# A change to a kernel

A Trainium2 kernel in raw Bass. Each change is traced through the code before it is run; then its result is given, and at the end why.

## The inputs

From the reference program:

~~~python
D_MODEL = 1024
BATCH = 1
SEQ = 4096
DEPTH = 1
DEC_BATCH = 8
DEC_SEQ = 16
PAST_LEN = 1024
CHUNK = 64
SSD_WIDTH = D_MODEL // 2
SSD_HEAD_DIM = 64
SSD_HEADS = SSD_WIDTH // SSD_HEAD_DIM
SSD_GROUPS = 2
SSD_HEADS_PER_GROUP = SSD_HEADS // SSD_GROUPS
SSD_STATE = 128
CONV_WIDTH = 4
CONV_DIM = SSD_WIDTH + 2 * SSD_GROUPS * SSD_STATE
GMLP_WIDTH = D_MODEL - SSD_WIDTH
GMLP_GROUPS = 8
GMLP_GROUP_DIM = GMLP_WIDTH // GMLP_GROUPS
GMLP_CHUNK = 128
IN_PROJ = SSD_WIDTH + CONV_DIM + SSD_HEADS + 2 * GMLP_WIDTH
N_EXPERT_GROUPS = 4
EXPERTS_PER_GROUP = 8
N_EXPERTS = N_EXPERT_GROUPS * EXPERTS_PER_GROUP
TOP_K_IN_GROUP = 2
D_EXPERT = 256
MOE_BLOCK = 128
EPS = 1e-6
kernel_name = "hybrid_ssd_gmlp_hmoe_stream_step"
~~~

The reference program's inputs, by name, type and shape:

~~~text
x_prompt: float32 [1, 4096, 1024]
x_sample: float32 [8, 16, 1024]
cache_conv: float32 [1, 8, 3, 1024]
state_ssm: float32 [1, 8, 8, 64, 128]
norm1_g: float32 [1, 1024]
w_in: float32 [1, 1024, 2568]
conv_w: float32 [1, 4, 1024]
conv_b: float32 [1, 1024]
dt_bias: float32 [1, 8]
a_log: float32 [1, 8]
d_skip: float32 [1, 8]
ssm_norm_g: float32 [1, 512]
ln_v_g: float32 [1, 512]
ln_v_b: float32 [1, 512]
w_spatial: float32 [1, 8, 128, 128]
b_spatial: float32 [1, 8, 128]
w_out: float32 [1, 1024, 1024]
norm2_g: float32 [1, 1024]
w_router_group: float32 [1, 1024, 4]
b_router_group: float32 [1, 4]
w_router_expert: float32 [1, 1024, 32]
b_router_expert: float32 [1, 32]
w_gate: float32 [1, 32, 1024, 256]
w_up: float32 [1, 32, 1024, 256]
w_down: float32 [1, 32, 256, 1024]
final_norm_g: float32 [1024]
~~~

## The kernel

This version passes the check below. Parts that the changes do not touch are left out, as marked.

~~~python
from contextlib import ExitStack
import concourse.bass as bass
from concourse import mybir
F32 = mybir.dt.float32
I32 = mybir.dt.int32
U32 = mybir.dt.uint32
ALU = mybir.AluOpType
ACT = mybir.ActivationFunctionType
AX = mybir.AxisListType
P = 128
D = 1024
KD = D // P
SEQ = 4096
NP = SEQ // P
NT = NP + 1
T = NT * P
SB, SL = 8, 16
H, HD = 8, 64
G, N = 2, 128
W = H * HD
CD = W + 2 * G * N
CB = CD // P
CW = 4
INP = W + CD + H + 2 * W
COL_Z, COL_X, COL_DT, COL_GU, COL_GV = 0, W, W + CD, W + CD + H, W + CD + H + W
NG, EG = 4, 8
NE = NG * EG
DE = 256
NR = NG + NE
R_G1, R_CBIAS, R_CW = 0, KD, KD + CB
R_BSP = R_CW + CW * CB
# ... lines 32 to 38 stand in the diff
BIG = 1e30
class Steps:
    def __init__(self, eng, sem, fence=lambda n, k: None):
        self.eng, self.sem, self.base, self.n, self.fence = eng, sem, 0, 0, fence
    def inc(self, ins):
        self.n += 1
        ins.then_inc(self.sem, 1)
# ... lines 46 to 52 left out
        self.before, self.per_turn = self.base + self.n, per_turn
# ... lines 54 to 58 left out
def after(eng, sem, n):
    if isinstance(n, int) and n <= 0:
        return
    eng.wait_ge(sem, n)
DVE_TURN, POOL_TURN = 102, 32
def build(nc, x_prompt, x_sample, cache_conv, state_ssm, norm1_g, w_in, conv_w, conv_b, dt_bias, a_log,
# ... lines 65 to 68 left out
    with ctx:
        def sb(name, shape, dt=F32):
            return ctx.enter_context(nc.sbuf_tensor(name, shape, dt))
        def ps(name, shape):
            return ctx.enter_context(nc.psum_tensor(name, shape, F32))
        def sem(name):
            return ctx.enter_context(nc.semaphore(name))
        x2_d = nc.dram_tensor("x2_rows", [T, D], F32).ap()
# ... lines 77 to 86 stand in the diff
        tri_s = sb("tri_s", [P, P])
        blk_s = sb("blk_s", [P, P])
# ... lines 89 to 94 left out
        g2_b = sb("g2_b", [P, D])
        lng_b = sb("lng_b", [P, W])
        lnb_b = sb("lnb_b", [P, W])
        small_b = sb("small_b", [P, 3 * H])
        dtb_b, alog_b, dsk_b = (small_b[:, k * H:(k + 1) * H] for k in range(3))
        aneg_b = sb("aneg_b", [P, H])
        rb_b = sb("rb_b", [P, NR])
        wr_sb = sb("wr_sb", [P, KD, NR])
        wsT = sb("wsT", [P, H, P])
        slot_zero = sb("slot_zero", [P, NE * T // P // 8], I32)
        cols = sb("cols", [P, NROW])
        x_in = [sb(f"x_in{u}", [P, D]) for u in range(2)]
# ... lines 107 to 110 left out
        xc = sb("xc", [P, CB, P])
# ... lines 112 to 115 left out
        gv = sb("gv", [P, W])
# ... lines 117 to 119 left out
        xw = sb("xw", [P, W])
        state = sb("state", [P, W])
        yb = sb("yb", [P, W])
        tmp = sb("tmp", [P, W])
# ... lines 124 to 126 left out
        rows = h2[0:NROW, 0:P]
# ... lines 128 to 153 left out
        tcol = sb("tcol", [P, 5])
# ... lines 155 to 158 left out
        PB = [ps(f"PB{u}", [P, 512]) for u in range(2)]
        TB = [ps(f"TB{u}", [P, 4, P]) for u in range(2)]
        SS = ps("SS", [P, 2, 512])
        YB = ps("YB", [P, 512])
        MB = ps("MB", [P, 512])
        dt_p, acs_p, tot_p = MB[:, 0:H], MB[:, H:2 * H], MB[:, 2 * H:3 * H]
# ... lines 165 to 167 left out
        names = """consts w_scaled eout_a cols_full cols_out ws_full ws_out
# ... lines 169 to 179 left out
            tab_cols tab_rows tab_half fenced tables gx_T gx_out0 gx_out1 gu_full silu_out hb_ready hbT_full hbT_out dn_full dn_out0 dn_out1
            fin_add fin_idx fin_sq fin_r fin_out""".split()
# ... lines 182 to 201 stand in the diff
        x2_tiles = x2_d.rearrange("(t p) d -> t p d", p=P)
# ... lines 203 to 213 left out
        def take(n):
            used[0] += n
            assert used[0] <= ARENA, used[0]
            return arena[:, used[0] - n:used[0]]
        CMW = SB * (P + SL)
        st_old = take(SB * W).rearrange("p (q b n) -> p q b n", q=SB, b=4)
        st_T = take(SB * W).rearrange("p (q w) -> p q w", q=SB)
        cmask = take(G * CMW).rearrange("p (g w) -> p g w", g=G)
        bmask = take(G * SB * N).rearrange("p (g q n) -> p g q n", g=G, q=SB)
        wsT_s = take(H * P).rearrange("p (h t) -> p h t", h=H)
        ws_nat = take(H * P).rearrange("p (h t) -> p h t", h=H)
        xT_s = take(CB * SB * (SL + CW - 1)).rearrange("p (b q l) -> p b q l", b=CB, q=SB)
        cache_sb = take(CD)
        adt_e = take(W)
# ... lines 228 to 234 stand in the diff
        FB = 4
        y_row = [[take(D) for _ in range(2)] for _ in range(FB)]
# ... lines 237 to 240 left out
        fidx = [take(2).bitcast(I32) for _ in range(FB)]
        wts = [take(2) for _ in range(FB)]
        def half(b):
            return slice(4 * b, 4 * b + 4)
        def flat(ap):
            return ap.rearrange("p a b -> p (a b)")
# ... lines 247 to 254 left out
        def over_tiles(eng, turn, steps=None, per_turn=0):
# ... lines 256 to 269 left out
        def transpose8(pe, src, waits, done):
            for b in range(2):
                for sm, n in waits(b):
                    after(pe, s[sm], n)
                for k in range(4):
                    mm = nc.tensor.transpose(TB[b][:, k, :], src(4 * b + k), ident[:])
                mm.then_inc(s[done], 1)
        def block_of(t):
            return lambda c: t[:, c * P:(c + 1) * P]
        def project(pe, u, out, col, n, done, waits):
            for sm, v in waits:
                pe.wait_ge(s[sm], v)
            for k in range(KD):
                mm = nc.tensor.matmul(out, hT[u][:, k, :], w_in_sb[:, k, col:col + n], start=k == 0, stop=k == KD - 1)
            mm.then_inc(s[done], 1)
        def pe_turn(pe, tn):
# ... lines 286 to 362 left out
            if tn.next2:
                pe.wait_ge(s["x_scaled"], i + 3)
# ... lines 365 to 368 left out
            transpose8(pe, block_of(ycat),
                       lambda b: [("xT_out", 2 * i + 5 + b) if tn.next2 else ("xb_out", 2 * i + 1 + b)], "ycT_full")
            if tn.next:
# ... lines 372 to 378 stand in the diff
                else:
                    pe.wait_ge(*((s["ycat_hi"], i + 1) if b == 0 else (s["x2_half"], 2 * i)))
# ... lines 381 to 384 left out
        def pe_router(pe, i):
            pe.wait_ge(s["h2T_out"], 2 * i)
            pe.wait_ge(*((s["rank_read"], NP) if isinstance(i, int) and i == NT else (s["cb_read"], i + 1)))
# ... lines 388 to 390 left out
        def pe_rank(pe, i, after_decay=False):
            pe.wait_ge(s["pick_ready"], i)
            if after_decay:
                pe.wait_ge(s["smp_dec_out"], 1)
# ... lines 395 to 410 stand in the diff
                    mm = nc.tensor.transpose(TB[q % 2][:, k, :], st_old[:, q, k, :], ident[:])
                mm.then_inc(s["smp_st_T"], 1)
        def pe_sample_states(pe):
            pe.wait_ge(s["smp_masks"], 3)
            pe.wait_ge(s["smp_st_out"], SB)
# ... lines 416 to 421 left out
            pe.wait_ge(s["lg_read"], NP)
# ... lines 423 to 432 stand in the diff
            pe_router(pe, NT)
            pe_rank(pe, NT)
            for k in range(4):
# ... lines 436 to 462 stand in the diff
            i, j, u = tn.i, tn.j, tn.u
# ... lines 464 to 469 left out
            for b in range(2):
                act.wait_ge(s["xbcT_full"], 2 * i + 1 + b)
                if tn.sample:
                    for k in range(4):
                        ins = nc.scalar.activation(xT_s[:, 4 * b + k, :, CW - 1:],
                                                   TB[b][:, k, :].rearrange("p (q l) -> p q l", q=SB), ACT.Copy)
                else:
                    act.wait_ge(s["halo_saved"], i + 1)
                    ins = nc.scalar.activation(xT[:, half(b), CW - 1:], TB[b][:, :, :], ACT.Copy)
# ... lines 479 to 553 left out
        def act_sample_setup(act):
            R = SB * (CW - 1)
            act.wait_ge(s["smp_cache_T"], 1)
            for b in range(2):
                for k in range(4):
                    ins = nc.scalar.activation(xT_s[:, 4 * b + k, :, 0:CW - 1],
                                               SS[:, b, k * R:(k + 1) * R].rearrange("p (q l) -> p q l", q=SB), ACT.Copy)
                ins.then_inc(s["smp_cache_out"], 1)
            for q in range(SB):
                act.wait_ge(s["smp_st_T"], q + 1)
                nc.scalar.activation(st_T[:, q, :], flat(TB[q % 2][:, :, :]), ACT.Copy).then_inc(s["smp_st_out"], 1)
        def act_end(act):
            act_x2sq(act, NP, NP // 2, NP % 2)
            act_h2T(act, NT)
            act.wait_ge(s["gexin_ready"], NT)
            nc.scalar.activation(gexo[:, :], gex[:, :], ACT.Exp).then_inc(s["gexout_ready"], 1)
# ... lines 570 to 577 stand in the diff
                act_xsq(act, 0, u)
                act_xT(act, u, u)
            act.wait_ge(s["proj0"], 1)
            nc.scalar.activation(xbc[:, 0:512], PB[0][:, :], ACT.Copy).then_inc(s["xbc0_out"], 1)
            act.wait_ge(s["proj1"], 1)
            nc.scalar.activation(xbc[:, 512:], PB[1][:, :], ACT.Copy).then_inc(s["xbc1_out"], 1)
            act.wait_ge(s["proj_gu"], 1)
# ... lines 585 to 590 stand in the diff
            nc.scalar.activation(zz[0][:, :], PB[1][:, :], ACT.Copy).then_inc(s["z_out"], 1)
            over_tiles(act, lambda tn: act_turn(act, tn))
        V = nc.vector
# ... lines 594 to 597 left out
        def dve_turn(dve, st, tn):
# ... lines 599 to 659 left out
            V.tensor_tensor(ycat[:, W:], tmp[:, :], gu[u][:, :], ALU.mult).then_inc(s["ycat_hi"], 1)
# ... lines 661 to 664 left out
            st.link(V.tensor_tensor(heads(tmp[:, :]), heads(SS[:, 0, :]), per_head(e_out[:, 0:H]), ALU.mult))
# ... lines 666 to 674 stand in the diff
            if tn.prev:
                dve_slots(dve, st, i)
            dve.wait_ge(s["yr_ready"], i + 1)
            for g in range(G):
                c = slice(g * 256, (g + 1) * 256)
                ins = V.tensor_scalar(ycat[:, c], yb[:, c], rs[:, 2 + g:3 + g], None, ALU.mult)
            ins.then_inc(s["ycat_ready"], 1)
# ... lines 682 to 688 left out
                V.tensor_tensor(x_res[u][:, c], x_res[u][:, c], PB[b][:, :], ALU.add).then_inc(s["x2_half"], 1)
# ... lines 690 to 698 left out
            V.tensor_scalar(x_in[u][:, :], x_in[u][:, :], rs[:, 0:1], None, ALU.mult).then_inc(s["x_scaled"], 1)
        def dve_v(dve, st, t):
            dve.wait_ge(s["gv_out"], t + 1)
            st.inc(V.bn_stats(bn6[:, :], gv[:, :]))
            st.wait()
            if not isinstance(t, int):
                V.memset(spare[:, 3:4], 0.0)
            V.bn_aggr(mv[:, :], bn6[:, :]).then_inc(s["bn_ready"], 1)
            dve.wait_ge(s["vr_ready"], t + 1)
            st.link(V.tensor_scalar(gv[:, :], gv[:, :], mv[:, 0:1], rs[:, 4:5], ALU.subtract, ALU.mult))
            st.link(V.tensor_tensor(gv[:, :], gv[:, :], lng_b[:, :], ALU.mult))
            V.tensor_tensor(gv[:, :], gv[:, :], lnb_b[:, :], ALU.add).then_inc(s["v_ready"], 1)
        def dve_dt(dve, st, t):
            dve.wait_ge(s["dt_done"], t + 1)
            V.tensor_tensor(dtw[:, 0, :], dt_p, dtb_b, ALU.add).then_inc(s["dt_read"], 1)
            dve.wait_ge(s["dt_read"], t + 1)
            V.scalar_tensor_tensor(out=dtw[:, 1, :], in0=dtw[:, 0, :], scalar=-1.0, in1=dtw[:, 0, :],
                                   op0=ALU.mult, op1=ALU.min).then_inc(s["dtneg_ready"], 1)
            dve.wait_ge(s["dtexp_ready"], t + 1)
            st.link(V.tensor_scalar(dtw[:, 3, :], dtw[:, 2, :], 2.0, None, ALU.add))
            V.reciprocal(dtw[:, 4, :], dtw[:, 3, :]).then_inc(s["dtrec_ready"], 1)
# ... lines 720 to 769 left out
        def dve_sample_masks(dve, st):
            dve.wait_ge(s["smp_zero"], 2)
            dve.wait_ge(s["xc_ready"], NT)
            for g in range(G):
                ins = V.tensor_copy(cmask[:, g, :].rearrange("p (q w) -> p q w", q=SB)[:, :, 0:SL],
                                    xc[:, 6 + g, :].rearrange("p (q l) -> p q l", q=SB))
            ins.then_inc(s["smp_masks"], 1)
            for g in range(G):
                ins = V.tensor_tensor(bmask[:, g, :, :],
                                      btok[:, g * N:(g + 1) * N].rearrange("p (a n) -> p a n", a=1).broadcast_to([P, SB, N]),
                                      row_s[:, :].rearrange("p (q a) -> p q a", a=1).broadcast_to([P, SB, N]), ALU.mult)
            ins.then_inc(s["smp_masks"], 1)
            V.tensor_copy(heads(adt_e), per_head(adt[:, :])).then_inc(s["smp_masks"], 1)
        def dve_sample_states(dve, st):
            dve.wait_ge(s["smp_dec_out"], 1)
            for n in range(8):
                b, w = n // 2, n % 2
                o = st_old[:, half(w), b, :]
# ... lines 788 to 794 stand in the diff
            st.inc(V.memset(carry[:, :], 0.0))
# ... lines 796 to 821 stand in the diff
            if not isinstance(n, int):
# ... lines 823 to 920 left out
        def sp_turn(sp, tn):
# ... lines 922 to 926 left out
            if tn.prev:
                sp.wait_ge(s["h2_ready"], i)
                sp.dma_start(at_tile(x2_tiles, i - 1), x_res[v][:, :]).then_inc(x2_stored, 16)
                sp.dma_start(at_tile(h2_tiles, i - 1), h2[:, :]).then_inc(h2_stored, 16)
# ... lines 931 to 933 left out
            if tn.next:
                sp.dma_start(at_tile(ys_tiles, 2 * T // P + i), at_tile(x_tiles, i)).then_inc(ys_filled, 16)
            if isinstance(i, int) and i == NP - 1:
# ... lines 937 to 988 stand in the diff
            sp.dma_start(x_in[0][:, :], input_tile(2)).then_inc(x_loaded[0], 16)
            sp.wait_ge(s["consts"], 1)
# ... lines 991 to 997 stand in the diff
        SURE = 2 * T // P // 2
        def entry(eng, row, at, low, high):
            return eng.value_load(tab[0:1, row, bass.ds(at, 1)], min_val=low, max_val=high)
        def pairs_used(eng):
# ... lines 1002 to 1010 stand in the diff
            return used
        def dve_tables(dve, st):
            nb, some, pend, pstart, nth = (eqt[:, :], em[:, :], oh[:, 0, :], oh[:, 1, :], oh[:, 2, :])
            ni = slots32[:, 0:NE]
            col = [rt[:, c:c + 1] for c in range(12)]
            block, ebase, kth, start, place, last = col[0:6]
# ... lines 1017 to 1036 left out
            st.link(V.tensor_scalar(place, place, float(T // P - 1), float(P), ALU.min, ALU.mult))
            st.inc(V.scalar_tensor_tensor(out=place, in0=ebase, scalar=float(T), in1=place, op0=ALU.mult, op1=ALU.add))
# ... lines 1039 to 1046 stand in the diff
            st.inc(V.tensor_scalar(last, tok0[:, :], 1.0, None, ALU.add))
            st.wait()
# ... lines 1049 to 1051 left out
            V.tensor_scalar(tcol[:, 4:5], start, 1.0, None, ALU.add).then_inc(s["tab_cols"], 1)
# ... lines 1053 to 1058 left out
            V.tensor_copy(pend_i[0:1, :], MB[0:1, 0:P]).then_inc(s["tables"], 1)
        def dve_rows_of_picks(dve, st):
            pstart = oh[:, 1, :]
            shape2 = [P, 2 * NT, NE]
            def over_t(x):
                return x.rearrange("p (a e) -> p a e", a=1).broadcast_to(shape2)
            pk = flat(pickk[:, :, :])
            st.link(V.tensor_copy(pickk[:, :, :], picks[:, :, 0:2]))
            st.link(V.tensor_tensor(pos_t, over_t(iota_e[:, :]), pk.rearrange("p (t a) -> p t a", a=1).broadcast_to(shape2), ALU.is_equal))
            st.link(V.tensor_tensor(pos_t, pos_t, over_t(pstart), ALU.mult))
            st.link(V.tensor_reduce(pk, pos_t, AX.X, ALU.add))
# ... lines 1070 to 1101 stand in the diff
            pool.wait_ge(h2_stored, 16 * NT)
            def gather(p):
                offs = [entry(pool, TAB_OFF, 2 * p + u, 0, NE * T - P) for u in range(2)]
                for u in range(2):
                    after(pool, gathered[u], 16 * p)
                    pool.dma_start(idx[u][:, :], slot_d[bass.ds(offs[u], P), :]).then_inc(idx_loaded[u], 16)
# ... lines 1108 to 1117 left out
        def pe_rows(pe, b, u, j):
            pe.wait_ge(gathered[u], 16 * (j + 1))
            for k in range(2):
                after(pe, s[f"gx_out{k}"], b)
                for c in range(4):
# ... lines 1123 to 1131 stand in the diff
            for k in range(KD):
                mm = nc.tensor.matmul(PB[u][:, :], hT[u][:, k, :], arena[:, bass.ds(slot + k * 2 * DE, 2 * DE)],
                                      start=k == 0, stop=k == KD - 1)
            mm.then_inc(s["gu_full"], 1)
        def pe_table_rows(pe):
            pe.wait_ge(s["tab_cols"], 1)
            pe.wait_ge(s["rank_read"], NT)
            for c in range(4):
                mm = nc.tensor.transpose(MB[0:1, c * P:(c + 1) * P], tcol[:, c:c + 1], ident[:])
            mm.then_inc(s["tab_rows"], 1)
            pe.wait_ge(s["tab_half"], 1)
# ... lines 1143 to 1148 stand in the diff
            pe.wait_ge(s["h2_ready"], NT)
            def pair(j):
                for u in range(2):
                    b = 2 * j + u
                    nj, nu = (j, 1) if u == 0 else (j + 1, 0)
                    pe_gate_up(pe, 2 * nj + nu, nu)
                    pe.wait_ge(s["hb_ready"], b + 1)
                    after(pe, s["hbT_out"], b)
                    for k in range(2):
# ... lines 1158 to 1164 stand in the diff
                        for k in range(2):
                            mm = nc.tensor.matmul(SS[:, n, :], hTb[:, k, :],
                                                  arena[:, bass.ds(slot + KD * 2 * DE + k * D + n * 512, 512)],
                                                  start=k == 0, stop=k == 1)
                    mm.then_inc(s["dn_full"], 1)
# ... lines 1170 to 1173 left out
        def act_phase2(act):
            act.wait_ge(x2_stored, 16 * NT)
            act.wait_ge(ys_filled, 16 * NP)
# ... lines 1177 to 1186 stand in the diff
                for u in range(2):
                    b = 2 * j + u
                    act.wait_ge(s["hbT_full"], b + 1)
                    after(act, s["dn_full"], b + 1)
                    nc.scalar.activation(hTb, YBv, ACT.Copy).then_inc(s["hbT_out"], 1)
                    silu(b + 1, 1 - u)
                    rows0(b + 2, u)
                    act.wait_ge(s["dn_full"], b + 2)
                    after(act, ys_stored[u], 16 * j)
                    nc.scalar.activation(x_res[u][:, 0:512], SS[:, 0, :], ACT.Copy).then_inc(s["dn_out0"], 1)
                    act.wait_ge(s["dn_out1"], b + 1)
                    act.wait_ge(s["dn_out0"], b + 1)
                    act.dma_start(at_tile(ys_tiles, b), x_res[u][:, :]).then_inc(ys_stored[u], 16)
            rows0(0, 0)
# ... lines 1201 to 1210 stand in the diff
                after(dve, s["hbT_full"], b - 1)
                V.tensor_tensor(hb2[u], silu_g[u], PB[u][:, DE:], ALU.mult).then_inc(s["hb_ready"], 1)
            def pair(j):
                for u in range(2):
                    b = 2 * j + u
                    gate(b + 1, 1 - u)
                    rows1(b + 2, u)
                    dve.wait_ge(s["dn_full"], b + 2)
                    after(dve, ys_stored[u], 16 * j)
                    V.tensor_copy(x_res[u][:, 512:], SS[:, 1, :]).then_inc(s["dn_out1"], 1)
            dve.wait_ge(x2_stored, 16 * NT)
            dve.wait_ge(s["tables"], 1)
# ... lines 1223 to 1228 stand in the diff
            for r in range(FB):
# ... lines 1230 to 1243 left out
        def sp_phase3(sp):
            whole(sp, pairs_used(sp))
            sp.dma_start(gf_b, final_norm_g.rearrange("(a n) -> a n", a=1).broadcast_to([P, D])).then_inc(gf_loaded, 16)
            def load(q, r):
                sp.dma_start(x_row[r], at_tile(x2_tiles, FB * q + r)).then_inc(fx_loaded[r], 16)
            for r in range(FB):
                load(0, r)
            def turn(q, r):
# ... lines 1252 to 1256 left out
                if not isinstance(q, int) or ahead(q, r, FB):
                    load(q + 1, r)
# ... lines 1259 to 1265 stand in the diff
            for u in range(2):
# ... lines 1267 to 1269 left out
            def gather(q, r):
                t = FB * q + r
                pool.wait_ge(s["fin_idx"], t + 1)
# ... lines 1273 to 1299 left out
        def dve_phase3(dve, used):
            def prepare(q, r):
# ... lines 1302 to 1313 stand in the diff
                                       op0=ALU.mult, op1=ALU.add).then_inc(fin_one, 1)
                if not (isinstance(t, int) and t == 0):
                    scale(*ahead(q - 1, r, FB - 1))
                dve.wait_ge(fin_one, t + 1)
# ... lines 1318 to 1322 left out
            def scale(q, r):
# ... lines 1324 to 1326 left out
                count = 2 * q + r // 2
# ... lines 1328 to 1337 left out
        def _(pe):
# ... lines 1339 to 1341 left out
        def _(act):
            act_phase1(act)
            act_phase3(act, act_phase2(act))
        @block.vector
# ... lines 1346 to 1353 stand in the diff
            pool_phase3(pool, pool_phase2(pool))
        @block.sync
        def _(sp):
# ... lines 1357 to 1380 left out
~~~

## The check

Each version is built for the chip and then run in the instruction-level simulator with its race detector on. The run must end, and the outputs must be finite and agree with the reference within bounds. A version can fail by a data race, a semaphore race, a deadlock, NaN or inf, wrong values, a read of memory that it has not written, or a refusal by the build. The simulator fills memory that was never written with NaN and refuses most reads of bytes that still belong to an earlier tile.

## Change 1, to the kernel above

~~~diff
--- before.py
+++ after.py
@@ -32,7 +32,9 @@
 R_SG = R_BSP + H
 R_BSS = R_SG + W // P
 NROW = R_BSS + H
-N_CONST = 5 + SB + 3 + 2 + 3 + 2
+N_ROWS = 6
+N_CONST = 3 + 2 + 3 + 2 + 1
+W_GROUPS = ((COL_X, 512), (COL_X + 512, 512 + H), (COL_GU, 512), (COL_GV, 512), (COL_Z, 512))
 NBLK = 2 * T // P + NE
 EPS = 1e-6
 ARTANH = (2.000000007681758, 0.6666632164140268, 0.40024595229739224, 0.27965157758356346, 0.28157778304302755)
@@ -77,10 +79,11 @@
         h2_d = nc.dram_tensor("h2_rows", [T, D], F32).ap()
         ys_d = nc.dram_tensor("expert_rows", [NBLK * P, D], F32).ap()
         slot_d = nc.dram_tensor("slot_tokens", [NE * T, 1], I32).ap()
-        ARENA = KD * INP
+        W_IN = KD * INP
+        ARENA = W_IN + KD * D
         arena = sb("arena", [P, ARENA])
-        w_in_sb = arena[:, :].rearrange("p (k n) -> p k n", k=KD)
-        w_out_sb = sb("w_out_sb", [P, KD, D])
+        w_in_sb = arena[:, 0:W_IN].rearrange("p (k n) -> p k n", k=KD)
+        w_out_sb = arena[:, W_IN:].rearrange("p (k n) -> p k n", k=KD)
         ident = sb("ident", [P, P])
         tri = sb("tri", [P, P])
         stri = sb("stri", [P, P])
@@ -182,20 +185,20 @@
         s = {n: sem(n) for n in names}
         x_loaded = [sem(f"x_loaded{u}") for u in range(2)]
         res_loaded = [sem(f"res_loaded{u}") for u in range(2)]
-        win_loaded = [sem(f"win_loaded{k}") for k in range(2)]
-        const_loaded, ws_loaded, wout_loaded = sem("const_loaded"), sem("ws_loaded"), sem("wout_loaded")
+        win_loaded = [sem(f"win_loaded{k}") for k in range(len(W_GROUPS))]
+        rows_loaded, const_loaded, wout_loaded = sem("rows_loaded"), sem("const_loaded"), sem("wout_loaded")
         slots_zeroed, scattered = sem("slots_zeroed"), sem("scattered")
         x2_stored, h2_stored = sem("x2_stored"), sem("h2_stored")
-        convp_stored, convs_stored, vs_stored, ssm_stored = (sem(n) for n in ("convp_stored", "convs_stored", "vs_stored", "ssm_stored"))
-        smp_cache_loaded, smp_st_loaded, smp_ws_loaded = sem("smp_cache_loaded"), sem("smp_st_loaded"), sem("smp_ws_loaded")
-        w_loaded, ys_filled = sem("w_loaded"), sem("ys_filled")
+        convp_stored, convs_stored, ssm_stored = (sem(n) for n in ("convp_stored", "convs_stored", "ssm_stored"))
+        smp_loaded = sem("smp_loaded")
+        w_loaded, wd_loaded, ys_filled = (sem(n) for n in ("w_loaded", "wd_loaded", "ys_filled"))
         idx_loaded = [sem(f"idx_loaded{u}") for u in range(2)]
         gathered = [sem(f"gathered{u}") for u in range(2)]
         ys_stored = [sem(f"ys_stored{u}") for u in range(2)]
         fx_loaded = [sem(f"fx_loaded{r}") for r in range(4)]
         fy_gathered = [sem(f"fy_gathered{r}") for r in range(4)]
         fy_stored = [sem(f"fy_stored{u}") for u in range(2)]
-        gf_loaded, fin_w, fin_one, pool_fin = (sem(n) for n in ("gf_loaded", "fin_w", "fin_one", "pool_fin"))
+        gf_loaded, fin_one, pool_fin = (sem(n) for n in ("gf_loaded", "fin_one", "pool_fin"))
         dve_step, pool_step = sem("dve_step"), sem("pool_step")
         x_tiles = x_prompt.rearrange("a (t p) d -> (a t) p d", p=P)
         y_tiles = y_prompt.rearrange("a (t p) d -> (a t) p d", p=P)
@@ -228,7 +231,9 @@
         st_dec = take(4 * SB)
         used[0] = 0
         WSLOT = KD * 2 * DE + 2 * D
-        SLOT = [take(WSLOT) for _ in range(2)]
+        SLOT_AT = [W_IN, 0]
+        SLOT = [arena[:, a:a + WSLOT] for a in SLOT_AT]
+        take(WSLOT)
         pickk = take(2 * NT).rearrange("p (t a) -> p t a", a=2)
         pos_t = take(2 * NT * NE).rearrange("p (t e) -> p t e", e=NE)
         used[0] = 0
@@ -372,7 +377,7 @@
                 project(pe, v, dt_p, COL_DT, H, "dt_done", [("cb_read", 1) if tn.first else ("rank_read", i)])
             pe.wait_ge(s["ycT_out"], 2 * (i + 1))
             if tn.first:
-                pe.wait_ge(s["w_scaled"], 2)
+                pe.wait_ge(s["w_scaled"], len(W_GROUPS) + 1)
             for b in range(2):
                 if tn.next:
                     pe.wait_ge(s[("gu_out", "z_out")[b]], i + 2)
@@ -395,16 +400,14 @@
             nc.tensor.matmul(rk_p, stri[:], oh[:, 2, :], start=True, stop=True)
             nc.tensor.matmul(cnt_p, ones[:], oh[:, 2, :], start=True, stop=True).then_inc(s["rank_done"], 1)
         def pe_sample_setup(pe):
-            pe.wait_ge(smp_cache_loaded, 16)
+            pe.wait_ge(smp_loaded, 16 * (SB + 2))
             pe.wait_ge(s["state_ready"], NP + 1)
             R = SB * (CW - 1)
             for c in range(CB):
                 mm = nc.tensor.transpose(SS[:, c // 4, (c % 4) * R:(c % 4 + 1) * R], cache_sb[0:R, c * P:(c + 1) * P],
                                          ident[0:R, 0:R])
             mm.then_inc(s["smp_cache_T"], 1)
-            pe.wait_ge(smp_ws_loaded, 16 * SB)
             transpose8(pe, lambda c: ws_nat[:, c, :], lambda b: [("ycT_out", 2 * NP - 1 + b)], "smp_ws_T")
-            pe.wait_ge(smp_st_loaded, 16)
             for q in range(SB):
                 pe.wait_ge(*((s["smp_ws_out"], q + 1) if q < 2 else (s["smp_st_out"], q - 1)))
                 for k in range(4):
@@ -423,10 +426,6 @@
             for b in range(4):
                 mm = nc.tensor.matmul(sd_p[:, b * SB:(b + 1) * SB], adt_e[:, b * P:(b + 1) * P], row_s[:], start=True, stop=True)
             mm.then_inc(s["smp_dec_full"], 1)
-            for n in range(8):
-                after(pe, s["smp_new"], n)
-                nc.tensor.matmul(SS[:, 1, :], xw[:, (n // 2) * P:(n // 2 + 1) * P],
-                                 flat(bmask[:, n // 4, half(n % 2), :]), start=True, stop=True).then_inc(s["states_done"], 1)
         def pe_end(pe, tn):
             pe.wait_ge(s["h2_ready"], NT)
             transpose8(pe, block_of(h2), lambda b: [("ycT_out", 2 * NT - 1 + b)], "h2T_full")
@@ -436,27 +435,27 @@
                 mm = nc.tensor.transpose(YB[:, k * P:(k + 1) * P], state[:, k * P:(k + 1) * P], ident[:])
                 if k == 0:
                     mm.then_inc(s["dn_full"], 1)
+                if k == 1:
+                    mm.then_inc(s["gu_full"], 1)
             mm.then_inc(s["stateT_full"], 1)
         def pe_phase1(pe):
             pe.wait_ge(s["consts"], 1)
             pe.wait_ge(s["x_scaled"], 1)
             transpose8(pe, block_of(x_in[0]), lambda b: [], "xT_full")
-            pe.wait_ge(const_loaded, 16 * N_CONST)
+            pe.wait_ge(rows_loaded, 16 * N_ROWS)
             nc.tensor.transpose(MB[:, 0:NROW], rows[0:NROW, :], ident[0:NROW, 0:NROW]).then_inc(s["cols_full"], 1)
-            pe.wait_ge(ws_loaded, 16)
+            pe.wait_ge(s["x_scaled"], 2)
+            transpose8(pe, block_of(x_in[1]), lambda b: [("xT_out", 1 + b)], "xT_full")
+            project(pe, 0, PB[0][:, :], COL_X, 512, "proj0", [("xT_out", 2), ("w_scaled", 1)])
+            project(pe, 0, PB[1][:, :], COL_X + 512, 512, "proj1", [("w_scaled", 2)])
+            project(pe, 0, PB[0][:, :], COL_GU, 512, "proj_gu", [("xbc0_out", 1), ("w_scaled", 3)])
+            project(pe, 0, PB[1][:, :], COL_GV, 512, "proj_gv", [("xbc1_out", 1), ("w_scaled", 4)])
+            project(pe, 0, dt_p, COL_DT, H, "dt_done", [("cols_out", 1)])
+            project(pe, 0, PB[1][:, :], COL_Z, 512, "proj_z", [("gv_out", 1), ("w_scaled", 5)])
             for b in range(2):
                 for k in range(4):
                     mm = nc.tensor.transpose(SS[:, b, k * P:(k + 1) * P], xc[:, 4 * b + k, :], ident[:])
             mm.then_inc(s["ws_full"], 1)
-            pe.wait_ge(s["x_scaled"], 2)
-            transpose8(pe, block_of(x_in[1]), lambda b: [("xT_out", 1 + b)], "xT_full")
-            pe.wait_ge(s["w_scaled"], 1)
-            project(pe, 0, PB[0][:, :], COL_X, 512, "proj0", [("xT_out", 2)])
-            project(pe, 0, PB[1][:, :], COL_X + 512, 512, "proj1", [])
-            project(pe, 0, PB[0][:, :], COL_GU, 512, "proj_gu", [("xbc0_out", 1)])
-            project(pe, 0, PB[1][:, :], COL_GV, 512, "proj_gv", [("xbc1_out", 1)])
-            project(pe, 0, dt_p, COL_DT, H, "dt_done", [("cols_out", 1)])
-            project(pe, 0, PB[1][:, :], COL_Z, 512, "proj_z", [("gv_out", 1)])
             pe.wait_ge(s["ws_out"], 2)
             over_tiles(pe, lambda tn: pe_turn(pe, tn))
         def act_turn(act, tn):
@@ -570,8 +569,6 @@
             act.wait_ge(s["stateT_full"], 1)
             nc.scalar.activation(tmp[:, :], YB[:, :], ACT.Copy).then_inc(s["stateT_out"], 1)
         def act_phase1(act):
-            act.wait_ge(const_loaded, 16 * N_CONST)
-            nc.scalar.activation(aneg_b[:, :], alog_b, ACT.Exp).then_inc(s["eout_a"], 1)
             for u in range(2):
                 if u == 1:
                     act.wait_ge(s["xr_ready"], 1)
@@ -585,6 +582,8 @@
             nc.scalar.activation(gu[0][:, :], PB[0][:, :], ACT.Gelu_apprx_tanh).then_inc(s["gu_out"], 1)
             act.wait_ge(s["proj_gv"], 1)
             nc.scalar.activation(gv[:, :], PB[1][:, :], ACT.Gelu_apprx_tanh).then_inc(s["gv_out"], 1)
+            act.wait_ge(const_loaded, 16 * N_CONST)
+            nc.scalar.activation(aneg_b[:, :], alog_b, ACT.Exp).then_inc(s["eout_a"], 1)
             act.wait_ge(s["dtneg_ready"], 1)
             nc.scalar.activation(dtw[:, 2, :], dtw[:, 1, :], ACT.Exp).then_inc(s["dtexp_ready"], 1)
             act.wait_ge(s["proj_z"], 1)
@@ -666,9 +665,7 @@
             st.link(V.tensor_tensor(yb[:, :], yb[:, :], tmp[:, :], ALU.add))
             dve.wait_ge(s["zs_ready"], i + 1)
             V.tensor_tensor(yb[:, :], yb[:, :], zz[u][:, :], ALU.mult).then_inc(s["gated_ready"], 1)
-            if tn.sample:
-                dve_sample_states(dve, st)
-            else:
+            if not tn.sample:
                 dve.wait_ge(s["states_done"], i + 1)
                 st.link(V.tensor_tensor(heads(state[:, :]), heads(state[:, :]), per_head(e_out[:, H:2 * H]), ALU.mult))
                 V.tensor_tensor(state[:, :], state[:, :], SS[:, 1, :], ALU.add).then_inc(s["state_ready"], 1)
@@ -788,7 +785,7 @@
                 d = st_dec[:, b * SB + 4 * w:b * SB + 4 * w + 4].rearrange("p (q a) -> p q a", a=1).broadcast_to([P, 4, N])
                 dve.wait_ge(s["states_done"], NP + 1 + n)
                 st.link(V.tensor_tensor(o, o, d, ALU.mult))
-                V.tensor_tensor(o, o, SS[:, 1, :].rearrange("p (q n) -> p q n", q=4), ALU.add).then_inc(s["smp_new"], 1)
+                V.tensor_tensor(o, o, SS[:, n % 2, :].rearrange("p (q n) -> p q n", q=4), ALU.add).then_inc(s["smp_new"], 1)
         def dve_phase1(dve):
             st = Steps(dve, dve_step)
             V.memset(xT[:, :, 0:CW - 1], 0.0).then_inc(s["halo_saved"], 1)
@@ -796,26 +793,26 @@
             V.memset(state[:, :], 0.0).then_inc(s["state_ready"], 1)
             dve_scale_x(dve, 0, 0)
             dve_scale_x(dve, 1, 1)
+            dve.wait_ge(s["cols_full"], 1)
+            V.tensor_copy(cols[:, :], MB[:, 0:NROW]).then_inc(s["cols_out"], 1)
+            dve.wait_ge(s["cols_out"], 1)
+            for g, (c, n) in enumerate(W_GROUPS):
+                dve.wait_ge(win_loaded[g], 16)
+                for k in range(KD):
+                    ins = V.tensor_scalar(w_in_sb[:, k, c:c + n], w_in_sb[:, k, c:c + n], cols[:, R_G1 + k:R_G1 + k + 1], None, ALU.mult)
+                ins.then_inc(s["w_scaled"], 1)
             dve.wait_ge(s["eout_a"], 1)
             st.link(V.tensor_scalar(aneg_b[:, :], aneg_b[:, :], -1.0, None, ALU.mult))
-            dve.wait_ge(s["cols_full"], 1)
-            V.tensor_copy(cols[:, :], MB[:, 0:NROW]).then_inc(s["cols_out"], 1)
+            dve_dt(dve, st, 0)
+            dve_v(dve, st, 0)
             dve.wait_ge(s["ws_full"], 1)
             for b in range(2):
                 V.tensor_tensor(wsT[:, half(b), :], SS[:, b, :].rearrange("p (h t) -> p h t", h=4), over(tri, 4),
                                 ALU.mult).then_inc(s["ws_out"], 1)
-            dve.wait_ge(s["cols_out"], 1)
-            for k in range(KD):
-                if k % 4 == 0:
-                    dve.wait_ge(win_loaded[k // 4], 16)
-                ins = V.tensor_scalar(w_in_sb[:, k, :], w_in_sb[:, k, :], cols[:, R_G1 + k:R_G1 + k + 1], None, ALU.mult)
-            ins.then_inc(s["w_scaled"], 1)
             dve.wait_ge(wout_loaded, 16)
             for k in range(W // P):
                 ins = V.tensor_scalar(w_out_sb[:, k, :], w_out_sb[:, k, :], cols[:, R_SG + k:R_SG + k + 1], None, ALU.mult)
             ins.then_inc(s["w_scaled"], 1)
-            dve_dt(dve, st, 0)
-            dve_v(dve, st, 0)
             over_tiles(dve, lambda tn: dve_turn(dve, st, tn), st, DVE_TURN)
             return st
         def fence(n, k):
@@ -937,52 +934,53 @@
                 sp.wait_ge(s["xbc1_out"], NP)
                 sp.dma_start(conv_prompt[0, 0, :, :], xbc[P - CW + 1:, :]).then_inc(convp_stored, 16)
                 sp.wait_ge(s["dt_done"], NT)
-                sp.dma_start(cache_sb[0:SB * (CW - 1), :], cache_conv.rearrange("a q l c -> (a q l) c")).then_inc(smp_cache_loaded, 16)
-                sp.dma_start(st_old, state_ssm.rearrange("a q (b h) d n -> (h d) (a q) b n", b=4)).then_inc(smp_st_loaded, 16)
+                sp.dma_start(cache_sb[0:SB * (CW - 1), :], cache_conv.rearrange("a q l c -> (a q l) c")).then_inc(smp_loaded, 16)
+                sp.dma_start(st_old, state_ssm.rearrange("a q (b h) d n -> (h d) (a q) b n", b=4)).then_inc(smp_loaded, 16)
                 sp.wait_ge(s["smp_zero"], 1)
                 for q in range(SB):
                     c = slice(q * SL, (q + 1) * SL)
-                    sp.dma_start(ws_nat[c, :, c], w_spatial[0, :, 0:SL, 0:SL].rearrange("h t s -> t h s")).then_inc(smp_ws_loaded, 16)
+                    sp.dma_start(ws_nat[c, :, c], w_spatial[0, :, 0:SL, 0:SL].rearrange("h t s -> t h s")).then_inc(smp_loaded, 16)
             if tn.sample:
                 sp.wait_ge(s["xbc1_out"], NT)
                 for k in range(CW - 1):
                     sp.dma_start(conv_sample[0, :, k, :], xbc[SL - CW + 1 + k::SL, :]).then_inc(convs_stored, 16)
                 sp.wait_ge(s["v_ready"], NT)
-                sp.dma_start(gmlp_v_sample.rearrange("a q l c -> (a q l) c"), gv[:, :]).then_inc(vs_stored, 16)
-            if tn.end:
-                sp.wait_ge(s["smp_new"], 8)
-                sp.dma_start(ssm_sample.rearrange("a q (b h) d n -> (h d) (a q) b n", b=4), st_old).then_inc(ssm_stored, 16)
-                sp.wait_ge(s["stateT_out"], 1)
-                sp.dma_start(ssm_prompt.rearrange("a q (b h) d n -> (h d) (a q b) n", b=4),
-                             tmp[:, :].rearrange("p (b n) -> p b n", b=4)).then_inc(ssm_stored, 16)
+                sp.dma_start(gmlp_v_sample.rearrange("a q l c -> (a q l) c"), gv[:, :]).then_inc(convs_stored, 16)
+        def store_states(sp):
+            sp.wait_ge(s["smp_new"], 8)
+            sp.dma_start(ssm_sample.rearrange("a q (b h) d n -> (h d) (a q) b n", b=4), st_old).then_inc(ssm_stored, 16)
+            sp.wait_ge(s["stateT_out"], 1)
+            sp.dma_start(ssm_prompt.rearrange("a q (b h) d n -> (h d) (a q b) n", b=4),
+                         tmp[:, :].rearrange("p (b n) -> p b n", b=4)).then_inc(ssm_stored, 16)
         def sp_phase1(sp):
             for u in range(2):
                 sp.dma_start(x_in[u][:, :], input_tile(u)).then_inc(x_loaded[u], 16)
-            def row(dst, src):
-                sp.dma_start(dst, src).then_inc(const_loaded, 16)
-                count[0] += 1
-            count = [0]
-            row(rows[R_G1:R_G1 + KD, :], norm1_g.rearrange("a (k p) -> (a k) p", p=P))
-            row(rows[R_CBIAS:R_CBIAS + CB, :], conv_b.rearrange("a (k p) -> (a k) p", p=P))
-            row(rows[R_CW:R_BSP, :], conv_w.rearrange("a w (k p) -> (a w k) p", p=P))
-            row(rows[R_BSP:R_SG, :], b_spatial[0, :, :])
-            row(rows[R_SG:R_BSS, :], ssm_norm_g.rearrange("a (k p) -> (a k) p", p=P))
-            for q in range(SB):
-                row(rows[R_BSS:NROW, q * SL:(q + 1) * SL], b_spatial[0, :, 0:SL])
-            for k, w in enumerate((dt_bias, a_log, d_skip)):
-                row(small_b[:, k * H:(k + 1) * H], w.broadcast_to([P, H]))
-            row(rb_b[:, 0:NG], b_rg.broadcast_to([P, NG]))
-            row(rb_b[:, NG:], b_re.broadcast_to([P, NE]))
-            row(g2_b[:, :], norm2_g.broadcast_to([P, D]))
-            row(lng_b[:, :], ln_v_g.broadcast_to([P, W]))
-            row(lnb_b[:, :], ln_v_b.broadcast_to([P, W]))
-            row(wr_sb[:, :, 0:NG], w_rg[0, :, :].rearrange("(k p) n -> p k n", p=P))
-            row(wr_sb[:, :, NG:], w_re[0, :, :].rearrange("(k p) n -> p k n", p=P))
-            assert count[0] == N_CONST, count
-            sp.dma_start(xc[:, :, :], w_spatial[0, :, :, :].rearrange("h t s -> t h s")).then_inc(ws_loaded, 16)
+            def small(dst, src, loaded=const_loaded):
+                sp.dma_start(dst, src).then_inc(loaded, 16)
+                count[loaded] += 1
+            count = {rows_loaded: 0, const_loaded: 0}
+            small(rows[R_G1:R_G1 + KD, :], norm1_g.rearrange("a (k p) -> (a k) p", p=P), rows_loaded)
+            small(rows[R_CBIAS:R_CBIAS + CB, :], conv_b.rearrange("a (k p) -> (a k) p", p=P), rows_loaded)
+            small(rows[R_CW:R_BSP, :], conv_w.rearrange("a w (k p) -> (a w k) p", p=P), rows_loaded)
+            small(rows[R_BSP:R_SG, :], b_spatial[0, :, :], rows_loaded)
+            small(rows[R_SG:R_BSS, :], ssm_norm_g.rearrange("a (k p) -> (a k) p", p=P), rows_loaded)
+            small(rows[R_BSS:NROW, :].rearrange("h (q l) -> h q l", q=SB),
+                  b_spatial[0, :, 0:SL].rearrange("h (a l) -> h a l", a=1).broadcast_to([H, SB, SL]), rows_loaded)
             w_rows = w_in[0, :, :].rearrange("(k p) n -> p k n", p=P)
-            for k in range(2):
-                sp.dma_start(w_in_sb[:, half(k), :], w_rows[:, half(k), :]).then_inc(win_loaded[k], 16)
+            for k, (c, n) in enumerate(W_GROUPS):
+                sp.dma_start(w_in_sb[:, :, c:c + n], w_rows[:, :, c:c + n]).then_inc(win_loaded[k], 16)
+                if k == 0:
+                    for q, w in enumerate((dt_bias, a_log, d_skip)):
+                        small(small_b[:, q * H:(q + 1) * H], w.broadcast_to([P, H]))
+                    small(rb_b[:, 0:NG], b_rg.broadcast_to([P, NG]))
+                    small(rb_b[:, NG:], b_re.broadcast_to([P, NE]))
+                    small(g2_b[:, :], norm2_g.broadcast_to([P, D]))
+                    small(lng_b[:, :], ln_v_g.broadcast_to([P, W]))
+                    small(lnb_b[:, :], ln_v_b.broadcast_to([P, W]))
+                    small(wr_sb[:, :, 0:NG], w_rg[0, :, :].rearrange("(k p) n -> p k n", p=P))
+                    small(wr_sb[:, :, NG:], w_re[0, :, :].rearrange("(k p) n -> p k n", p=P))
+            small(xc[:, :, :], w_spatial[0, :, :, :].rearrange("h t s -> t h s"))
+            assert (count[rows_loaded], count[const_loaded]) == (N_ROWS, N_CONST), count
             sp.dma_start(x_res[0][:, :], input_tile(0)).then_inc(res_loaded[0], 16)
             sp.dma_start(w_out_sb[:, :, :], w_out[0, :, :].rearrange("(k p) n -> p k n", p=P)).then_inc(wout_loaded, 16)
             sp.wait_ge(s["xT_full"], 2)
@@ -991,7 +989,7 @@
             for k in range(8):
                 sp.dma_start(slot_d.rearrange("(c p n) a -> c p (n a)", c=8, p=P)[k, :, :], slot_zero[:, :]).then_inc(slots_zeroed, 16)
             over_tiles(sp, lambda tn: sp_turn(sp, tn))
-        TAB_OFF, TAB_SLOT, TAB_WAIT = 0, 1, 2
+        TAB_OFF, TAB_SLOT, TAB_NTH = 0, 1, 2
         hTb = xdt[:, 0:2 * P].rearrange("p (k t) -> p k t", k=2)
         silu_g = [ycat[:, 0:DE], ycat[:, DE:2 * DE]]
         YBv = YB[:, 0:2 * P].rearrange("p (k t) -> p k t", k=2)
@@ -1002,9 +1000,11 @@
             return eng.value_load(misc[0:1, 0:1], min_val=SURE, max_val=NBLK // 2)
         def over_pairs(eng, pair):
             used = pairs_used(eng)
+            assert SURE % 2
             pair(0)
-            with eng.Fori(1, SURE) as j:
-                pair(j)
+            with eng.Fori(0, (SURE - 1) // 2) as m:
+                pair(2 * m + 1)
+                pair(2 * m + 2)
             with eng.Fori(SURE, NBLK // 2) as j:
                 with eng.If(j < used):
                     pair(j)
@@ -1039,8 +1039,8 @@
             st.link(V.tensor_copy(ni[:, 0:1], kth))
             st.link(V.tensor_scalar(ni[:, 0:1], ni[:, 0:1], 1, None, ALU.bitwise_and))
             st.inc(V.tensor_scalar(tcol[:, 0:1], place, float(NE * T), None, ALU.add))
-            st.inc(V.tensor_scalar(tcol[:, 1:2], ni[:, 0:1], float(WSLOT), None, ALU.mult))
-            st.inc(V.tensor_scalar(tcol[:, 2:3], kth, 1.0, 48.0, ALU.add, ALU.mult))
+            st.inc(V.tensor_scalar(tcol[:, 1:2], ni[:, 0:1], float(SLOT_AT[1] - SLOT_AT[0]), float(SLOT_AT[0]), ALU.mult, ALU.add))
+            st.inc(V.tensor_scalar(tcol[:, 2:3], kth, 1.0, None, ALU.add))
             st.link(V.tensor_scalar(cmp, nth, tok0[:, :], None, ALU.is_le))
             st.link(V.tensor_reduce(start, cmp, AX.X, ALU.add))
             st.link(V.tensor_scalar(tcol[:, 3:4], start, float(NE - 1), None, ALU.min))
@@ -1070,32 +1070,40 @@
             st.link(V.scalar_tensor_tensor(out=rowpos[:, :, :], in0=pickk[:, :, :], scalar=float(P), in1=picks[:, :, 2:4],
                                            op0=ALU.mult, op1=ALU.add))
         def sp_phase2(sp):
-            def load(e, slot):
-                w = SLOT[slot]
-                gup = w[:, 0:KD * 2 * DE].rearrange("p (k n) -> p k n", k=KD)
-                dn = w[:, KD * 2 * DE:].rearrange("p (k n) -> p k n", k=2)
-                def of(x):
-                    return x[0, e, :, :] if isinstance(e, int) else x[0, bass.ds(e, 1), :, :].rearrange("a k n -> (a k) n")
-                sp.dma_start(gup[:, :, 0:DE], of(w_gate).rearrange("(k p) n -> p k n", p=P)).then_inc(w_loaded, 16)
-                sp.dma_start(gup[:, :, DE:], of(w_up).rearrange("(k p) n -> p k n", p=P)).then_inc(w_loaded, 16)
-                sp.dma_start(dn, of(w_down).rearrange("(k p) n -> p k n", p=P)).then_inc(w_loaded, 16)
+            def of(x, e):
+                return x[0, e, :, :] if isinstance(e, int) else x[0, bass.ds(e, 1), :, :].rearrange("a k n -> (a k) n")
+            def load_gate_up(e, slot):
+                gup = SLOT[slot][:, 0:KD * 2 * DE].rearrange("p (k n) -> p k n", k=KD)
+                sp.dma_start(gup[:, :, 0:DE], of(w_gate, e).rearrange("(k p) n -> p k n", p=P)).then_inc(w_loaded, 16)
+                sp.dma_start(gup[:, :, DE:], of(w_up, e).rearrange("(k p) n -> p k n", p=P)).then_inc(w_loaded, 16)
+            def load_down(e, slot):
+                dn = SLOT[slot][:, KD * 2 * DE:].rearrange("p (k n) -> p k n", k=2)
+                sp.dma_start(dn, of(w_down, e).rearrange("(k p) n -> p k n", p=P)).then_inc(wd_loaded, 16)
+            sp.wait_ge(s["x2_half"], 2 * NT)
+            load_gate_up(0, 0)
+            load_down(0, 0)
+            store_states(sp)
+            sp.wait_ge(s["tables"], 1)
+            sp.wait_ge(w_loaded, 32)
+            sp.wait_ge(wd_loaded, 16)
             sp.wait_ge(ssm_stored, 32)
-            sp.wait_ge(s["smp_new"], 8)
-            load(0, 0)
-            sp.wait_ge(s["tables"], 1)
-            sp.wait_ge(w_loaded, 48)
             experts = sp.value_load(misc[0:1, 1:2], min_val=1, max_val=NE)
             with sp.If(1 < experts):
-                load(entry(sp, 3, 1, 0, NE - 1), 1)
+                second = entry(sp, 3, 1, 0, NE - 1)
+                load_gate_up(second, 1)
+                load_down(second, 1)
             with sp.Fori(1, NE // 2) as m:
                 for c in range(2):
                     k = 2 * m + c
                     with sp.If(k < experts):
                         expert = entry(sp, 3, k, 0, NE - 1)
                         before = sp.value_load(pend_i[0:1, bass.ds(k - 2, 1)], min_val=1, max_val=NBLK + 1)
-                        sp.wait_ge(w_loaded, 48 * k)
+                        sp.wait_ge(w_loaded, 32 * k)
+                        sp.wait_ge(s["gu_full"], before)
+                        load_gate_up(expert, c)
+                        sp.wait_ge(wd_loaded, 16 * k)
                         sp.wait_ge(s["dn_full"], before)
-                        load(expert, c)
+                        load_down(expert, c)
         def pool_phase2(pool):
             pool.wait_ge(s["tables"], 1)
             pool.wait_ge(scattered, 32 * NT)
@@ -1123,9 +1131,8 @@
                     mm = nc.tensor.transpose(TB[k][:, c, :], x_in[u][:, (4 * k + c) * P:(4 * k + c + 1) * P], ident[:])
                 mm.then_inc(s["gx_T"], 1)
         def pe_gate_up(pe, b, u):
-            slot = entry(pe, TAB_SLOT, b, 0, WSLOT)
-            ready = entry(pe, TAB_WAIT, b, 48, 48 * NE)
-            pe.wait_ge(w_loaded, ready)
+            slot = entry(pe, TAB_SLOT, b, 0, W_IN)
+            pe.wait_ge(w_loaded, entry(pe, TAB_NTH, b, 1, NE) * 32)
             for k in range(2):
                 pe.wait_ge(s[f"gx_out{k}"], b + 1)
             after(pe, s["hb_ready"], b - 1)
@@ -1143,6 +1150,11 @@
             nc.tensor.transpose(MB[0:1, 0:P], tcol[:, 4:5], ident[:]).then_inc(s["tab_rows"], 1)
         def pe_phase2(pe):
             pe_table_rows(pe)
+            pe.wait_ge(s["smp_masks"], 3)
+            for n in range(8):
+                after(pe, s["smp_new"], n - 1)
+                nc.tensor.matmul(SS[:, n % 2, :], xw[:, (n // 2) * P:(n // 2 + 1) * P],
+                                 flat(bmask[:, n // 4, half(n % 2), :]), start=True, stop=True).then_inc(s["states_done"], 1)
             pe.wait_ge(s["stateT_out"], 1)
             pe.wait_ge(s["tables"], 1)
             pe.wait_ge(s["h2T_out"], 2 * NT)
@@ -1158,7 +1170,8 @@
                         mm = nc.tensor.transpose(YBv[:, k, :], hb2[u][:, k * P:(k + 1) * P], ident[:])
                     mm.then_inc(s["hbT_full"], 1)
                     pe_rows(pe, b + 2, u, j + 1)
-                    slot = entry(pe, TAB_SLOT, b, 0, WSLOT)
+                    slot = entry(pe, TAB_SLOT, b, 0, W_IN)
+                    pe.wait_ge(wd_loaded, entry(pe, TAB_NTH, b, 1, NE) * 16)
                     pe.wait_ge(s["hbT_out"], b + 1)
                     for n in range(2):
                         after(pe, s[f"dn_out{n}"], b)
@@ -1177,10 +1190,10 @@
             act.wait_ge(s["tables"], 1)
             def rows0(b, u):
                 act.wait_ge(s["gx_T"], 2 * b + 1)
-                after(act, s["gu_full"], b - 1)
+                after(act, s["gu_full"], b)
                 nc.scalar.activation(hT[u][:, half(0), :], TB[0][:, :, :], ACT.Copy).then_inc(s["gx_out0"], 1)
             def silu(b, u):
-                act.wait_ge(s["gu_full"], b + 1)
+                act.wait_ge(s["gu_full"], b + 2)
                 after(act, s["hb_ready"], b - 1)
                 nc.scalar.activation(silu_g[u], PB[u][:, 0:DE], ACT.Silu).then_inc(s["silu_out"], 1)
             def pair(j):
@@ -1201,10 +1214,10 @@
             rows0(1, 1)
             silu(0, 0)
             return over_pairs(act, pair)
-        def dve_phase2(dve):
+        def dve_phase2(dve, st):
             def rows1(b, u):
                 dve.wait_ge(s["gx_T"], 2 * b + 2)
-                after(dve, s["gu_full"], b - 1)
+                after(dve, s["gu_full"], b)
                 V.tensor_copy(hT[u][:, half(1), :], TB[1][:, :, :]).then_inc(s["gx_out1"], 1)
             def gate(b, u):
                 dve.wait_ge(s["silu_out"], b + 1)
@@ -1223,6 +1236,7 @@
             rows1(0, 0)
             rows1(1, 1)
             gate(0, 0)
+            dve_rows_of_picks(dve, st)
             return over_pairs(dve, pair)
         LAST = NP // FB
         def over_out(eng, turn):
@@ -1259,7 +1273,7 @@
             over_out(sp, turn)
             for u in range(2):
                 sp.wait_ge(fy_stored[u], 16 * (NP // 2 + 1 - u))
-            for sm, n in ((convp_stored, 1), (convs_stored, CW - 1), (vs_stored, 1), (ssm_stored, 2), (x2_stored, NT), (h2_stored, NT)):
+            for sm, n in ((convp_stored, 1), (convs_stored, CW), (ssm_stored, 2), (x2_stored, NT), (h2_stored, NT)):
                 sp.wait_ge(sm, 16 * n)
         def pool_phase3(pool, used):
             whole(pool, used)
@@ -1302,12 +1316,12 @@
                 t = FB * q + r
                 known = isinstance(t, int)
                 src = rowpos[:, t, :] if known else rowpos[:, bass.ds(t, 1), :].rearrange("p a c -> p (a c)")
-                V.tensor_copy(fidx[r], src).then_inc(s["fin_idx"], 1)
+                V.tensor_copy(fidx[r], src)
                 w = picks[:, t, 4:6] if known else picks[:, bass.ds(t, 1), 4:6].rearrange("p a c -> p (a c)")
-                V.tensor_copy(wts[r], w).then_inc(fin_w, 1)
+                V.tensor_copy(wts[r], w).then_inc(s["fin_idx"], 1)
             def turn(q, r):
                 t = FB * q + r
-                dve.wait_ge(fin_w, t + 1)
+                dve.wait_ge(s["fin_idx"], t + 1)
                 dve.wait_ge(fx_loaded[r], 16 * (q + 1))
                 dve.wait_ge(fy_gathered[r], 32 * (q + 1))
                 V.scalar_tensor_tensor(out=x_row[r], in0=y_row[r][0], scalar=wts[r][:, 0:1], in1=x_row[r],
@@ -1346,8 +1360,8 @@
         def _(dve):
             st = dve_phase1(dve)
             dve_tables(dve, st)
-            dve_rows_of_picks(dve, st)
-            dve_phase3(dve, dve_phase2(dve))
+            dve_sample_states(dve, st)
+            dve_phase3(dve, dve_phase2(dve, st))
         @block.gpsimd
         def _(pool):
             st = pool_phase1(pool)
~~~

### Trace

1. Hunks, in order.
- Constants: `N_ROWS`=6, `N_CONST`=11, five `W_GROUPS`.
- Arena: `w_out_sb` becomes the tail of `arena`.
- Semaphores: `win_loaded` x5; `rows_loaded`, `smp_loaded`, `wd_loaded` added; `ws_loaded`, `vs_stored`, `fin_w` gone.
- `SLOT_AT`=[W_IN, 0].
- `w_scaled` wait 2 becomes 6.
- Sample setup: one `smp_loaded` wait.
- The eight sample-state matmuls move to `pe_phase2`, alternating SS banks.
- `pe_end`: `gu_full` gains one increment.
- `pe_phase1`: projections precede the `xc` transposes.
- `act_phase1`: `const_loaded` wait and `aneg_b` move after `gv_out`.
- DVE: sample states leave the turn; startup reordered; weights scaled by column group.
- SP: state stores move to phase 2; loads regrouped.
- Phase 2: `TAB_NTH`, paired static loop, split loads, `gu_full` shift, `dve_rows_of_picks` moved.
- Phase 3: `fin_w` folded into `fin_idx`.

2. Arena arithmetic. INP = 512+1024+8+1024 = 2568, W_IN = 8*2568 = 20544, ARENA = 20544+8192 = 28736. The former arena plus the separate `w_out_sb` was the same total, so space does not grow. WSLOT = 4096+2048 = 6144; slot 0 covers 20544..26688, slot 1 covers 0..6144. `tcol[:, 1:2]` gives 20544 for an even kth and 0 for an odd one, matching `SLOT_AT`.

3. Column groups. COL_X=512 gives 512..1024; the second gives 1024..1544, which includes COL_DT=1536..1544; then GU 1544..2056, GV 2056..2568, Z 0..512. All 2568 columns are covered once. DVE raises `w_scaled` five times, then once for `w_out`: 6, equal to `len(W_GROUPS) + 1`. The dt projection has no own `w_scaled` wait, but it follows the wait for 4 on the same queue. Closed by `("w_scaled", 2)`.

4. Constant counts. `rows_loaded` receives G1, CBIAS, CW, BSP, SG, BSS: six. `const_loaded` receives 3 small, 2 bias, 3 broadcast, 2 router and `xc`: eleven. The assert holds. The BSS load has destination [8, 8, 16] and a source broadcast to the same shape; a repeated source is permitted.

5. Readers of constants. `aneg_b` is computed after `act.wait_ge(const_loaded, 16 * N_CONST)` and raises `eout_a`. DVE waits `eout_a` before `dve_dt` and `dve_v`, so `dtb_b`, `lng_b` and `lnb_b` are covered. That leaves `xc`, which the same semaphore now announces; who waits for it on PE?

6. The old code had `pe.wait_ge(ws_loaded, 16)` directly before the `xc` transposes. That wait is removed and the load now ends in `const_loaded`. In the new `pe_phase1` the waits before `nc.tensor.transpose(SS[:, b, k * P:(k + 1) * P], xc[:, 4 * b + k, :], ident[:])` are: `consts`, `x_scaled` 1 and 2, `rows_loaded` 96, `xT_out`, `w_scaled` 1 to 5, `xbc0_out`, `xbc1_out`, `cols_out`, `gv_out`. None is `const_loaded`.

7. Is one of these implied by `const_loaded`? ACT issues `gv_out` and only then reaches its `const_loaded` wait; `xbc0_out` and `xbc1_out` are earlier still. On DVE, `w_scaled` 5 follows `cols_out` and `win_loaded[4]`, before the `eout_a` wait. `cols_out` follows `cols_full`, which follows `rows_loaded`. `proj_z` needs `gv_out` and `w_scaled` 5 only. So no chain in these printed startup lines passes through the `xc` load. The bodies of the x scaling helpers are left out, but they stand before the ACT constant wait.

8. Could DMA order help? SP issues `xc` after all five weight groups, so even the completion of `win_loaded[4]` covers only an earlier transfer. The Trainium skill's DMA page states that two DMAs through one engine are not ordered in completion, and that the full semaphore count is what shows landing. Between `win_loaded[4]` and the transposes lie eight DVE scalings and eight matmuls, a time gap, not an order. The write of `xc` by DMA and the read by PE are therefore unordered on every schedule: a data race. If the load is late, the transposes read unwritten bytes.

9. Sample-state matmuls. `n` writes bank n%2 after `smp_new` reaches n-1, which is the read by n-2: n=2 needs 1, n=7 needs 6. `states_done` is 32 from the prompt tiles, and DVE waits 33+n. Phase 2 down matmuls start after `hb_ready`, which DVE raises after all eight adds in its in-order queue. This closes.

10. `gu_full` offset. Gate-up of block b makes it b+2. `rows0(b)` overwrites hT read by block b-2, which made it b; `silu(b)` needs b+2. SP's `before` is pend+1, the value after the last of pend blocks. The shift is consistent.

11. Expert loads. Slot 0 is filled after `x2_half` 66, when the last projection has read `w_out_sb`. Slot 1 waits `ssm_stored` 32, so `st_old` at 0..4096 is stored first. `w_loaded` 32*k admits one expert's gate-up load at a time, and `wd_loaded` 16*k one expert's down load. PE's `TAB_NTH` multiples match. `pickk` and `pos_t` lie at 6144..8322, clear of both slots and of `bmask` at 10496. Whether `hb2` shares `tmp`, whose store no longer gates the first expert, is left out.

12. Paired loop: SURE = 2*33//2 = 33, odd; m = 0..15 gives pairs 1 to 32. Phase 3: the copy to `fidx[r]` precedes the `wts[r]` copy on DVE's FIFO, and the latter carries `fin_idx`. `convs_stored` receives 3+1 = CW.

13. Forecast: the first fault is at startup. PE reads `xc` with its only load announced on `const_loaded`, for which PE neither waits directly nor through ACT or DVE. The race detector should report the DMA write against the PE transpose. The remaining accesses traced appear ordered, so a data race ranks first.

Verdict before the run: it fails with a data race (chance of passing: 8 in 100).

### Result

The version failed with a data race.

~~~text
RaceCondition: Single-core race (core 0)
READ(xc) without proper synchronization with prior op WRITE(xc) that updates const_loaded to 176, but this READ only waited on const_loaded >= 160. The prior op is SDMA packets on HWDGE queue of SP (qSPDynamicHW) engines 0,1,2,3,4,5,6,7,8,9,10,11,12,13,14,15 (#23 on engine 0).
Prior Instruction I-7896 :  SP DMACopy out=[dt.float32@xc_set:[[1024, 128], [128, 8], [1, 128]]] in=[dt.float32@in_w_spatial_set:[[128, 128], [16384, 8], [1, 128]]] queue=qSPDynamicHW mode=Copy oob_is_err=True cce_op=AluOpType.bypass single_packet=False ant_dge_precooked=True  update:S[const_loaded]+=16
Current Instruction I-133 :  PE Matmult out=[dt.float32@SS_set:[[1024, 128], [1, 128]]] in=[dt.float32@ident_set:[[128, 128], [1, 128]], dt.float32@xc_set:[[1024, 128], [1, 128]]] start_tensor_calc=True stop_tensor_calc=True is_transpose=True tile_size=(128, 128) tile_position=(0, 0) 
~~~

## Trying a fix

Steps 6 and 7 found this fault. `WRITE(xc)`, I-7896, takes `const_loaded` to 176, which is 16 * `N_CONST`; PE's I-133 transposes `xc` into `SS` without that count. PE must wait for all 176 just before those transposes, which leaves the earlier projections free.

~~~diff
--- before.py
+++ after.py
@@ -453,4 +453,5 @@
             project(pe, 0, dt_p, COL_DT, H, "dt_done", [("cols_out", 1)])
             project(pe, 0, PB[1][:, :], COL_Z, 512, "proj_z", [("gv_out", 1), ("w_scaled", 5)])
+            pe.wait_ge(const_loaded, 16 * N_CONST)
             for b in range(2):
                 for k in range(4):
~~~

Eleven loads raise `const_loaded` to exactly 176, so the wait orders the whole `xc` write before the PE reads. SP issues those loads without waiting for PE, so no cycle arises, and no buffer grows. The risk is a second fault that the first one hid: the sample states and expert loads were also moved, and storage such as `hb2` is not printed. The printed orders there hold, which favours a pass. Chance of passing: 77 in 100.

The patched version passed the check.

The pass confirms that PE's wait for 176 removes the reported race and that no second fault stops the check; the patched version was not run on a chip. The patch cures the fault. The message credits the read with `const_loaded >= 160`, so the check already ordered it after the other ten loads, and what the wait adds is the `xc` load; the projections stay ahead of the wait. No run tested the moved sample states or expert loads alone. `hb2`, named as a risk, lies in left-out lines.

## Why change 1 failed

Data has landed only when the full semaphore count arrives; the Trainium skill's page "DMA: Bandwidth & Descriptors" gives this rule. Before the change, `xc` had its own semaphore, `ws_loaded`, and PE waited for its 16 directly ahead of the transposes. Nothing else orders the read, so on a chip a late load would put stale bytes into the transposes and so into `wsT`.

The trace in hindsight. Steps 6 to 8 decided it: the removed wait, the list of waits left on PE, and the refusal to infer landing from issue order. PE has no printed wait for 160; likely the checker credits the ten loads issued before weight groups 1 to 4 through `win_loaded`, while `xc` is issued after group 4. Steps 7 and 11 left open the bodies of the scaling helpers and whether `hb2` shares `tmp`, both in left-out lines. The patched version keeps those lines and passes, which shows only that they make no fault that this check finds.

To carry over. When a load is moved from its own semaphore to a shared one, list every engine that relied on the old semaphore and check that each use of the data is ordered, directly or through a chain, after a shared count that cannot be reached until this load has landed.
